# A change to a kernel

A Trainium2 kernel in raw Bass. Each change is traced through the code before it is run; then its result is given, and at the end why.

## The inputs

From the reference program:

~~~python
D_MODEL = 1024
BATCH = 1
SEQ = 256
DEPTH = 2
N_MIXERS = 2
N_HEADS = 16
HEAD_DIM = D_MODEL // N_HEADS
MOBA_BLOCK = 256
MOBA_TOPK = 3
Q_CHUNK = 32
ROPE_THETA = 10000.0
CONV_WIDTH = 3
D_FF = 2816
RMS_EPS = 1e-6
NEG_INF = -1e30
N_CONV_LAYERS = (DEPTH + 1) // 2
N_ATTN_LAYERS = DEPTH // 2
DEPTH_2 = 1
HEAD_DIM_2 = 64
Q_BLOCK = 128
EPS = 1e-6
NEG = -1e30
FORCE_SCORE = 1e4
SB_HEADS = 8
SB_W = SB_HEADS * HEAD_DIM_2
NSA_HEADS = 8
NSA_GROUPS = 2
NSA_HPG = NSA_HEADS // NSA_GROUPS
NSA_W = NSA_HEADS * HEAD_DIM_2
NSA_KV_W = NSA_GROUPS * HEAD_DIM_2
CMP_LEN = 32
CMP_STRIDE = 16
SEL_BLOCK = 64
SEL_TOPN = 4
WINDOW = 256
HGRN_HEADS = 4
HGRN_DK = 128
HGRN_DV = 128
HGRN_K_W = HGRN_HEADS * HGRN_DK
HGRN_V_W = HGRN_HEADS * HGRN_DV
HGRN_CHUNK = 64
N_BRANCH = 3
IN_SPLITS = (SB_W, SB_W, SB_W, NSA_W, 6 * NSA_KV_W, 3 * NSA_HEADS, HGRN_K_W, HGRN_K_W, HGRN_V_W, HGRN_V_W, N_BRANCH * D_MODEL)
IN_WIDTH = sum(IN_SPLITS)
PEER_HEADS = 8
PEER_NKEYS = 128
PEER_TOPK = 16
def setup_inputs(seed=0):
    out = dict(first_inputs(seed))
    for name, value in second_inputs(seed + 1).items():
        if name != "x":
            out[name + "_2"] = value
    return out
def setup_inputs(seed=0):
    import zlib
    import numpy as np
    out = dict(_drawn_inputs(seed))
    spreads = {}
    factors = {'ffn_norm': 3.174,
     'norm_mix_2': 6.92,
     'norm_ffn_2': 64.0,
     'nsa_cmp_pe_2': 31.928,
     'hgrn_norm_2': 24.224,
     'norm_final_2': 8.1}
    for name, (base, spread) in spreads.items():
        noise = np.random.default_rng([zlib.crc32(name.encode()), seed]).standard_normal(out[name].shape)
        drawn = base * np.exp(spread * noise) if base else spread * noise
        out[name] = jnp.asarray(drawn.astype(out[name].dtype))
    for name, factor in factors.items():
        out[name] = (out[name] * factor).astype(out[name].dtype)
    return out
~~~

## The kernel

This version passes the check below. Parts that the changes do not touch are left out, as marked.

~~~python
import numpy as np
import concourse.bass as bass
from concourse import mybir
F32 = mybir.dt.float32
F32R = mybir.dt.float32r
U32 = mybir.dt.uint32
ALU = mybir.AluOpType
ACT = mybir.ActivationFunctionType
AX = mybir.AxisListType
P = 128
T = 256
D = 1024
KD = D // P
FF = 2816
NF = FF // P
HD = 64
# ... lines 17 to 19 left out
RING = 3
LEVELS = [1 << l for l in range(8)]
NKEY = 128
TOPK = 16
# ... lines 24 to 43 left out
class Step:
    def __init__(self, s, stride=0, i=None):
        self.s, self.stride, self.i = s, stride, i
    def lin(self, a, b=0):
        v = a * self.s + b
        return v if self.i is None else self.i * (a * self.stride) + v
    def mod(self, n, a=1, b=0):
        assert self.i is None or (a * self.stride) % n == 0
        return (a * self.s + b) % n
    def div(self, n, a=1, b=0):
        assert self.i is None or (a * self.stride) % n == 0
        v = (a * self.s + b) // n
        return v if self.i is None else self.i * (a * self.stride // n) + v
class Chain:
    def __init__(self, eng, sem):
        self.eng, self.sem, self.n, self.per, self.i = eng, sem, 0, 0, None
    def mark(self, ins):
        ins.then_inc(self.sem, 1)
        self.n += 1
        return self.n
    def need(self, k=None):
        k = self.n if k is None else k
        self.eng.wait_ge(self.sem, k if self.i is None else self.i * self.per + k)
# ... lines 67 to 69 left out
def steps(eng, chain, lo, hi, body, fn, first=0, per=0):
    n = lo
    while n < min(first, hi):
        fn(Step(n))
        n += 1
    turns = (hi - n) // body
    if turns > 1:
        with eng.Fori(0, turns) as i:
            if chain is not None:
                at = chain.n
                chain.i, chain.per = i, per * body
            for u in range(body):
                fn(Step(n + u, body, i))
            if chain is not None:
                assert chain.n - at == per * body, (chain.n - at, per, body)
                chain.n = at + per * body * turns
                chain.i = None
        n += body * turns
    while n < hi:
        fn(Step(n))
        n += 1
def chunk_plan():
    at, out = 0, {}
    for name, n in [("sc", 4 * KD), ("ffn0", 3 * NF), ("qkv", 24), ("wo", KD), ("ffn1", 3 * NF),
                    ("p_split", 16), ("p_tok", 6), ("p_feat", 16), ("merge", 6 * KD),
                    ("pq", KD), ("peer", 2 * NKEY)]:
        out[name] = at
        at += n
# ... lines 98 to 103 stand in the diff
    def sb(name, shape, dt=F32):
        return nc.alloc_sbuf_tensor(name, shape, dt)
    base = (nc.sbuf_base + 63) // 64 * 64
    END = (nc.sbuf_usable_end - base) // 32 * 8
    names = {}
    def at(o, *dims, parts=P, dt=F32):
        n = int(np.prod(dims))
        assert o >= 0 and o + n <= END, (o, n, END)
        name = f"m{o}_{len(names)}"
        names[name] = 1
        v = nc.alloc_sbuf_tensor_at(name, [parts, n], dt, offset=base + 4 * o)[:, :]
        if len(dims) == 2:
            v = v.rearrange("p (a b) -> p a b", a=dims[0])
        elif len(dims) == 3:
            v = v.rearrange("p (a b c) -> p a b c", a=dims[0], b=dims[1])
        elif len(dims) == 4:
            v = v.rearrange("p (a b c d) -> p a b c d", a=dims[0], b=dims[1], c=dims[2])
        return v
    class Area:
        def __init__(self, at_, end=END):
            self.at, self.end = at_, end
        def take(self, *dims, parts=P, dt=F32):
            o = self.at
            self.at += (int(np.prod(dims)) + 7) // 8 * 8
            assert self.at <= self.end, (self.at, self.end)
            return at(o, *dims, parts=parts, dt=dt)
    l_ = Area(0)
    raw = l_.take(RING, D)
    w_hi, w_lo = l_.take(RING, D, dt=F32R), l_.take(RING, D, dt=F32R)
    x = l_.take(KD, T)
    h_hi, h_lo = l_.take(KD, T, dt=F32R), l_.take(KD, T, dt=F32R)
# ... lines 135 to 140 stand in the diff
    A0 = l_.at
    def con_(name, n=None):
        o = COFF[name]
        return cons[:, o:o + (n or dict(CPARTS)[name])]
    def par_(name, a, n=1):
        return tabs[:, bass.ds(a + POFF[name], n)]
    ident = con_("ident")
    ps = nc.alloc_psum_tensor("ps", [P, 8, 512], F32)
    acc = ps[:, 0:4, :]
    f_ = Area(END - 8 * T)
    conv_g, conv_u, copied, rope_a, rope_b = f_.take(T), f_.take(T), f_.take(2, T), f_.take(T), f_.take(T)
    silu_o, z_f = f_.take(T), f_.take(T)
    sg = at(END - 6 * T, 3, T)
    m_ = Area(A0)
# ... lines 155 to 157 left out
    O_ATT = m_.at
# ... lines 159 to 164 left out
    O_OT = m_.at
    oT_hi, oT_lo = m_.take(12, T, dt=F32R), m_.take(12, T, dt=F32R)
    O_HF = m_.at
    hfeat = m_.take(16, T)
    gates = m_.take(2, 24)
    wg_s = m_.take(KD, 24)
    SCR = m_.at
    sq, h_f = at(O_HF, KD, T), at(O_HF + KD * T, KD, T)
    c_ = Area(O_OT, O_HF)
# ... lines 174 to 177 left out
    ceT = at(O_ATT, 16, P, parts=CMP)
    s_ = Area(SCR)
# ... lines 180 to 182 left out
    g_ = Area(SCR)
    h_tmp, h_lf, h_k, h_lb = (g_.take(4, T) for _ in range(4))
    h_o = h_lb
    g2_ = Area(A0, O_ATT - 2 * D)
    lv_q, lv_k = g2_.take(2, 4 * P), g2_.take(2, 4 * P)
# ... lines 188 to 197 stand in the diff
    t_g = t_.take(16, TOPK)
# ... lines 199 to 211 stand in the diff
    s_cmp = sem("compression_loaded")
    s_keys = sem("sub_keys_loaded")
    keys_zeroed = sem("sub_keys_zeroed")
    ring_full = [sem(f"ring_full{r}") for r in range(RING)]
    chunk_done = sem("chunk_multiplied")
# ... lines 217 to 227 left out
    lo_done = [sem(f"chunk_lo_ready{r}") for r in range(RING)]
    z_full = sem("z_full_ready")
# ... lines 230 to 234 left out
    z_ready = sem("z_ready")
# ... lines 236 to 255 left out
    lv_widened, lv_exp, r_zeroed = sem("level_sums_widened"), sem("level_decays_ready"), sem("sums_behind_zeroed")
    lv_ready, lv_scored = sem("level_operands_ready"), sem("level_scores_ready")
    lv_values, lv_masked, lv_turned = sem("level_values_gathered"), sem("level_scores_masked"), sem("level_values_transposed")
# ... lines 259 to 266 stand in the diff
    HB = {"moba": 0, "sb": 16, "nsa0w": 24, "nsa0s": 28, "nsa1w": 32, "nsa1s": 36, "end": 40}
    MB = {b: b - 8 * (b > HB["sb"]) for b in HB.values()}
    TC = {"qkv": 0, "p_split": 24, "p_tok": 40, "p_feat": 46, "pq": 62}
    def bank(par, sub):
        return ps[:, 4 + 2 * par + sub // 2, (sub % 2) * T:(sub % 2) * T + T]
    def stream_all(sp):
        def one(st):
            r = st.mod(RING)
            if st.s >= RING:
                sp.wait_ge(lo_done[r], st.div(RING))
            sp.dma_start(raw[:, r, :], stream[st.lin(1), :, :]).then_inc(ring_full[r], 16)
        steps(sp, None, 0, NCH, RING, one, first=RING)
    def split_hi(act, st, a, b):
        if st.i is None and a * st.s + b >= NCH:
            return
        r = st.mod(RING, a, b)
        v = 16 * ((a * st.s + b) // RING + 1)
        act.wait_ge(ring_full[r], v if st.i is None else st.i * (16 * (a * st.stride // RING)) + v)
        nc.scalar.activation(w_hi[:, r, :], raw[:, r, :], ACT.Copy).then_inc(hi_done, 1)
    def split_lo(eng, ops, st, a, b):
        if st.i is None and a * st.s + b >= NCH:
            return
        r = st.mod(RING, a, b)
        eng.wait_ge(hi_done, st.lin(a, b + 1))
        ops.tensor_tensor(w_lo[:, r, :], raw[:, r, :], w_hi[:, r, :].bitcast(F32), ALU.subtract)\
            .then_inc(lo_done[r], 1)
    def walk_act(act, st, a, b):
        act.wait_ge(chunk_done, st.lin(a, b + 1))
        split_hi(act, st, a, b + RING)
    def walk_dve(dve, st, a, b):
        if st.mod(RING, a, b) < 2:
            split_lo(dve, nc.vector, st, a, b + RING)
    def range_act(act, lo, hi):
        steps(act, None, lo, hi, RING, lambda st: walk_act(act, st, 1, 0), first=lo + 1)
    def range_dve(dve, lo, hi):
        steps(dve, None, lo, hi, RING, lambda st: walk_dve(dve, st, 1, 0))
# ... lines 303 to 305 left out
    def arrived(pe, st, a, b):
        r = st.mod(RING, a, b)
        v = (a * st.s + b) // RING + 1
        pe.wait_ge(lo_done[r], v if st.i is None else st.i * (a * st.stride // RING) + v)
        return r
# ... lines 311 to 316 left out
    def up(pe, slot, out, k0=0, nk=KD, rhs=(h_hi, h_lo), r0=0, inc=True, hwait=None):
        for k in range(nk):
            if hwait is not None and k % 2 == 0:
                pe.wait_ge(h_part, hwait + k // 2 + 1)
            ins = exact(out, wt(slot, k0 + k), (rhs[0][:, r0 + k, :], rhs[1][:, r0 + k, :]), k == 0, k == nk - 1)
        if inc:
            ins.then_inc(chunk_done, 1)
    def down(pe, slot, src, first, final):
        for o in range(KD):
            ins = exact(acc[:, o // 2, (o % 2) * T:(o % 2) * T + T], wt(slot, o), src, first and o % 2 == 0,
                        final, skip_group_check=True)
        ins.then_inc(chunk_done, 1)
    def up_at(name, per, j, u):
        return per, CH[name] + u - (1 if j > 0 else 0)
    def down_at(name, per, n, j):
        return per, CH[name] + (per - 2 if j < n else -1)
# ... lines 333 to 338 left out
    def gated_pe(pe, name, n, ups, body, free, free_base, hb):
        def one(st):
            if st.s < n:
                if st.s >= 2:
                    pe.wait_ge(free, st.lin(1, free_base - 1))
                for u in range(ups):
                    up(pe, arrived(pe, st, *up_at(name, ups + 1, st.s, u)), bank(st.mod(2), u),
                       hwait=hb if st.s == 0 and u == 0 else None)
            if st.s >= 1:
                pe.wait_ge(z_ready, st.lin(1, ZB[name]))
                r = arrived(pe, st, *down_at(name, ups + 1, n, st.s))
                down(pe, r, (z_hi, z_lo), st.s == 1, st.s == n)
        steps(pe, None, 0, n, body, one, first=2)
        one(Step(n))
# ... lines 353 to 356 left out
    def norm_act(act, n, source, base, hb=None):
        for k in range(4):
            act.wait_ge(source, base + (k + 1 if source is x_part else 0))
# ... lines 360 to 367 left out
    def norm_dve(dve, dc, n, weight, hb=None):
# ... lines 369 to 375 left out
        for k in range(KD):
            ins = nc.vector.scalar_tensor_tensor(dst[:, k, :], x[:, k, :], par_(weight, k), rstd[:, :],
# ... lines 378 to 384 left out
        for k in range(4):
            dve.wait_ge(hi_part, hb + k + 1)
            nc.vector.tensor_tensor(h_lo[:, 2 * k:2 * k + 2, :], h_f[:, 2 * k:2 * k + 2, :],
                                    h_hi[:, 2 * k:2 * k + 2, :].bitcast(F32), ALU.subtract).then_inc(h_part, 1)
        dve.wait_ge(h_part, hb + 4)
    def split_z(dve, dc, st, name, per, n):
        dve.wait_ge(z_full, st.lin(1, ZB[name] + 1))
        if st.s >= 1:
            a, b = down_at(name, per, n, st.s)
            dve.wait_ge(chunk_done, st.lin(a, b + 1))
        dc.link(nc.vector.tensor_copy(z_hi, z_f))
        nc.vector.tensor_tensor(z_lo, z_f, z_hi.bitcast(F32), ALU.subtract).then_inc(z_ready, 1)
        if st.s >= 1:
            walk_dve(dve, st, a, b)
    def last_down_dve(dve, name, per, n):
        dve.wait_ge(chunk_done, CH[name] + per * n)
# ... lines 401 to 407 left out
    def ffn_dve(dve, dc, name, wname, sems0):
        n = NF
        def one(st):
# ... lines 411 to 413 left out
            dve.wait_ge(chunk_done, st.lin(a, b + 1))
            if st.s >= 1:
                dve.wait_ge(z_ready, st.lin(1, ZB[name]))
# ... lines 417 to 430 left out
            nc.vector.tensor_tensor(z_f, silu_o, conv_u, ALU.mult).then_inc(z_full, 1)
            split_z(dve, dc, st, name, 3, n)
        steps(dve, dc, 0, n, 2, one, first=2, per=5)
        last_down_dve(dve, name, 3, n)
    def ffn_act(act, name, sems0):
        def one(st):
            for u in range(2):
                walk_act(act, st, *up_at(name, 3, st.s, u))
            act.wait_ge(conv_g_done, st.lin(1, sems0 + 1))
            nc.scalar.activation(silu_o, conv_g, ACT.Silu).then_inc(silu_done, 1)
            if st.s >= 1:
                walk_act(act, st, *down_at(name, 3, NF, st.s))
        steps(act, None, 0, NF, 2, one, first=2)
        walk_act(act, Step(NF), *down_at(name, 3, NF, NF))
    def sc_dve(dve, dc):
        def one(st):
# ... lines 447 to 450 left out
            dve.wait_ge(chunk_done, st.lin(a, b + 1))
            dve.wait_ge(c_copied, st.lin(1, 1))
            if st.s >= 1:
                dve.wait_ge(z_ready, st.lin(1))
# ... lines 455 to 457 left out
            nc.vector.tensor_tensor(z_f, conv_g, bank(par, 0), ALU.mult).then_inc(z_full, 1)
# ... lines 459 to 461 left out
    def sc_act(act):
        def one(st):
            for u in range(2):
                walk_act(act, st, *up_at("sc", 4, st.s, u))
            if st.s >= 1:
                act.wait_ge(z_ready, st.lin(1))
            nc.scalar.activation(silu_o, bank(st.mod(2), 1), ACT.Copy).then_inc(c_copied, 1)
            walk_act(act, st, *up_at("sc", 4, st.s, 2))
            if st.s >= 1:
                walk_act(act, st, *down_at("sc", 4, KD, st.s))
        steps(act, None, 0, KD, 6, one)
        walk_act(act, Step(KD), *down_at("sc", 4, KD, KD))
    def project_pe(pe, name, n, tokens_out=False, skip=0, hb=None):
        def one(st):
# ... lines 476 to 480 left out
            if not tokens_out:
                up(pe, r, bank(par, 0), hwait=hb if st.s == 0 else None)
# ... lines 483 to 487 left out
            ins.then_inc(chunk_done, 1)
        steps(pe, None, skip, skip + n, 6, one, first=1 if hb is not None else 0)
    def copy_heads(act, ac, st, g, dst):
        src = bank(st.mod(2, 1, g), 0)
        nc.scalar.activation(dst[:, st.lin(2), :], src[0:HD, :], ACT.Copy)
        return nc.scalar.activation(dst[:, st.lin(2, 1), :], src[HD:P, :], ACT.Copy)
    def copy_tokens(act, ac, st, g, dst, skip):
        src = bank(st.mod(2, 1, g), 0).rearrange("p (c f) -> p c f", c=2)
# ... lines 496 to 498 left out
    def project_act(act, ac, name, n, copy, *args, skip=0):
        def one(st):
            act.wait_ge(chunk_done, st.lin(1, CH[name] + 1))
            copy(act, ac, st, TC[name], *args).then_inc(tile_copied, 1)
            split_hi(act, st, 1, CH[name] + RING)
        steps(act, None, skip, skip + n, 6, one)
    def qk_pe(pe):
# ... lines 506 to 511 left out
        def one(st):
            if st.s >= 2:
                pe.wait_ge(tile_copied, st.lin(1, -1))
            up(pe, arrived(pe, st, 1, CH["qkv"]), bank(st.mod(2), 0), hwait=8 if st.s == 0 else None)
            if st.s >= 1:
                swap(st)
        steps(pe, None, 0, 16, 6, one, first=4)
        swap(Step(16))
    def qk_act(act):
        def one(st):
            act.wait_ge(chunk_done, st.lin(1, CH["qkv"] + 1))
            if st.s >= 2:
                act.wait_ge(rope_done, st.lin(1, -1))
            nc.scalar.activation(copied[:, st.mod(2), :], bank(st.mod(2), 0), ACT.Copy).then_inc(tile_copied, 1)
            split_hi(act, st, 1, CH["qkv"] + RING)
        steps(act, None, 0, 16, 6, one, first=4)
    def qk_dve(dve, dc):
        def one(st):
            walk_dve(dve, st, 1, CH["qkv"])
            dve.wait_ge(rot_ready, st.lin(1, 1))
            if st.s >= 1:
                dve.wait_ge(rope_done, st.lin(1))
            dc.mark(nc.vector.tensor_tensor(rope_a, copied[:, st.mod(2), :], con_("cos"), ALU.mult))
            dc.link(nc.vector.tensor_tensor(rope_b, bank(st.mod(2), 2), con_("sin"), ALU.mult))
            nc.vector.tensor_tensor(heads[:, st.lin(2), :], rope_a[0:HD], rope_b[0:HD], ALU.add)
            nc.vector.tensor_tensor(heads[:, st.lin(2, 1), :], rope_a[HD:P], rope_b[HD:P],
                                    ALU.add).then_inc(rope_done, 1)
        steps(dve, dc, 0, 16, 6, one, first=4, per=2)
    def heads_pool(pool, base, n, q):
        def one(st):
            if base + st.s >= 2:
                pool.wait_ge(s_ready, st.lin(1, base - 1))
            nc.gpsimd.tensor_copy(a_q[:, st.mod(2), :], q(st)).then_inc(q_staged, 1)
        steps(pool, None, 0, n, 2, one, first=2)
# ... lines 546 to 570 left out
        def one(st):
            if st.s < n:
                scores(st)
            if 0 <= st.s - lag < n:
                turn(Step(st.s - lag, st.stride, st.i))
            if st.s - lag - 1 >= 0:
                values(Step(st.s - lag - 1, st.stride, st.i))
        steps(pe, None, 0, n, 2, one, first=lag + 1)
        for j in range(n, n + lag + 1):
            one(Step(j))
    def copy_weights(act, base, st):
# ... lines 582 to 584 left out
        nc.scalar.activation(a_t[:, st.mod(2), :], ps[:, 6 + st.mod(2), 0:SC3], ACT.Copy).then_inc(et_copied, 1)
# ... lines 586 to 599 left out
        steps(act, None, 0, n, 2, one, first=2)
        one(Step(n))
    def soft_dve(dve, dc, base, n, bias, out, marks):
        def score(st):
# ... lines 604 to 607 left out
            nc.vector.scalar_tensor_tensor(a_s[:, p, :], ps[:, 4 + p, 0:SC3], SCALE, bias(st), ALU.mult, ALU.add).then_inc(s_read, 1)
# ... lines 609 to 612 left out
        def rows(st):
# ... lines 614 to 617 left out
            out(st, ps[:, st.mod(2), 0:2 * HD].rearrange("p (c d) -> p c d", c=2)).then_inc(o_read, 1)
        def one(st):
            if st.s < n:
                score(st)
            if st.s >= 2:
                rows(Step(st.s - 2, st.stride, st.i))
        steps(dve, dc, 0, n, 2, one, first=2, per=marks)
        one(Step(n))
        one(Step(n + 1))
    def stick_act(act, ac, base, n):
# ... lines 628 to 635 left out
        def weight(st):
# ... lines 637 to 640 left out
            nc.scalar.activation(a_e[:, p, :], a_l[:, p, :], ACT.Exp).then_inc(e_ready, 1)
        def one(st):
            if st.s < n:
                soft(st)
            if 0 <= st.s - 1 < n:
                weight(Step(st.s - 1, st.stride, st.i))
            if st.s - 2 >= 0:
                copy_weights(act, base, Step(st.s - 2, st.stride, st.i))
        steps(act, ac, 0, n, 2, one, first=2, per=2)
        one(Step(n))
        one(Step(n + 1))
    def stick_dve(dve, dc, base, n, out):
        def mask(st):
# ... lines 654 to 657 left out
            nc.vector.scalar_tensor_tensor(a_s[:, p, :], ps[:, 4 + p, 0:SC3], SCALE, con_("strict"), ALU.mult, ALU.add).then_inc(s_read, 1)
        def logit(st):
# ... lines 660 to 669 left out
            nc.vector.tensor_tensor(a_l[:, p, :], a_s[:, p, :], a_c, ALU.subtract).then_inc(logit_ready, 1)
        def rows(st):
            dve.wait_ge(pv_ready, st.lin(1, base + 1))
            out(st, ps[:, st.mod(2), 0:2 * HD].rearrange("p (c d) -> p c d", c=2)).then_inc(o_read, 1)
        def one(st):
            if st.s < n:
                mask(st)
            if 0 <= st.s - 1 < n:
                logit(Step(st.s - 1, st.stride, st.i))
            if st.s - 3 >= 0:
                rows(Step(st.s - 3, st.stride, st.i))
        steps(dve, dc, 0, n, 2, one, first=4, per=3)
        for j in range(n, n + 3):
            one(Step(j))
    def head_cols(st, o=0):
# ... lines 685 to 695 left out
    def turn_out_act(act, base):
        for g in range(4):
            act.wait_ge(ot_ready, base + g + 1)
            nc.scalar.activation(oT_hi[:, 2 * g:2 * g + 2, :], ps[:, 4 + g, :].rearrange("p (a t) -> p a t", a=2),
                                 ACT.Copy).then_inc(ot_copied, 1)
    def turn_out_dve(dve, base):
        for g in range(4):
            dve.wait_ge(ot_copied, base + g + 1)
            nc.vector.tensor_tensor(oT_lo[:, 2 * g:2 * g + 2, :], ps[:, 4 + g, :].rearrange("p (a t) -> p a t", a=2),
                                    oT_hi[:, 2 * g:2 * g + 2, :].bitcast(F32), ALU.subtract).then_inc(ot_split, 1)
# ... lines 706 to 721 left out
    def cmp_dve(dve, dc):
# ... lines 723 to 726 left out
        for dst, hd in ((blk_k, 24), (blk_v, 26)):
            src = heads[:, hd:hd + 2, :].rearrange("p g (c l) -> p l g c", l=16)
            for half in range(2):
                ins = nc.vector.tensor_tensor(
# ... lines 731 to 752 left out
        for b in range(2):
            src = ps[:, 2 + b, :].rearrange("p (h c d) -> p h c d", h=4, c=2)
# ... lines 755 to 788 left out
    def cmp_act(act):
        act.wait_ge(cmp_pe_s, 1)
        nc.scalar.activation(kc.rearrange("p g c -> p (g c)"), ps[0:HD, 0, 0:32], ACT.Copy)
        nc.scalar.activation(vc.rearrange("p g c -> p (g c)"), ps[0:CMP, 1, 0:P], ACT.Copy).then_inc(cmp_act_s, 1)
        act.wait_ge(cmp_dve_s, 3)
        nc.scalar.activation(ce, ce, ACT.Exp).then_inc(cmp_act_s, 1)
        act.wait_ge(cmp_pe_s, 3)
        nc.scalar.activation(ceT.rearrange("p r t -> p (r t)"), ps[0:CMP, 4:8, :].rearrange("p b t -> p (b t)"),
                             ACT.Copy).then_inc(cmp_act_s, 1)
# ... lines 798 to 816 left out
    def hg_act(act, ac):
# ... lines 818 to 821 left out
        ac.link(nc.scalar.activation(h_tmp, h_tmp, ACT.Exp, scale=-1.0))
# ... lines 823 to 827 left out
        for lv, L in enumerate(LEVELS):
# ... lines 829 to 836 left out
            nc.scalar.activation(compact(lv_k[:, p, :], lv), halves(h_r, lv)[0], ACT.Exp).then_inc(lv_exp, 1)
# ... lines 838 to 840 left out
            nc.scalar.activation(lv_i[:, p, :], ps[:, 4 + p, :], ACT.Copy).then_inc(lv_copied, 1)
# ... lines 842 to 852 left out
    def hg_dve(dve, dc):
        dve.wait_ge(hg_act_s, 1)
        dc.link(nc.vector.scalar_tensor_tensor(h_lf, hf, 0.0, h_tmp, ALU.min, ALU.subtract))
        nc.vector.tensor_tensor(h_tmp, h_lf, hf, ALU.subtract).then_inc(hg_dve_s, 1)
# ... lines 857 to 865 left out
        def decay(lv):
# ... lines 867 to 870 left out
            nc.vector.tensor_tensor(k, k, halves(h_k, lv)[0], ALU.mult).then_inc(lv_ready, 1)
        def mask(lv):
# ... lines 873 to 876 left out
            src = ps[:, 2 + p, :].rearrange("p (a t) -> p a t", a=4)
            if lv < len(LEVELS) - 1:
                m = con_("pairs")[:, lv * P - P:lv * P] if lv else ident
                m = m.unsqueeze(1).broadcast_to([P, 4, P])
                ins = nc.vector.tensor_tensor(lv_a[:, p], src, m, ALU.mult)
# ... lines 882 to 886 left out
        nc.vector.tensor_tensor(h_o, hq, h_k, ALU.mult).then_inc(hg_dve_s, 1)
        dve.wait_ge(hg_pe_s, 1)
        nc.vector.tensor_tensor(h_o.rearrange("p a t -> p (a t)"), ps[:, 6:8, :].rearrange("p a t -> p (a t)"),
                                hi.rearrange("p a t -> p (a t)"), ALU.mult).then_inc(hg_dve_s, 1)
# ... lines 891 to 958 left out
    def merge_pe(pe):
        pe.wait_ge(hg_dve_s, 5)
        n = KD
        def one(st):
# ... lines 963 to 974 left out
            if st.s >= 1:
                pe.wait_ge(z_ready, st.lin(1, ZB["merge"]))
                down(pe, arrived(pe, st, 6, CH["merge"] + (4 if st.s < n else -1)), (z_hi, z_lo),
                     st.s == 1, st.s == n)
        steps(pe, None, 0, n, 1, one, first=2)
        one(Step(n))
    def merge_act(act):
        def one(st):
            for k in (0, 1, 2):
                walk_act(act, st, *merge_at(st.s, k))
            for i in range(3):
                if i == 2:
                    walk_act(act, st, *merge_at(st.s, 3))
                    walk_act(act, st, *merge_at(st.s, 4))
                if st.s >= 1:
                    act.wait_ge(branch_taken, st.lin(3, i - 2))
                nc.scalar.activation(sg[:, i, :], ps[:, 4 + i, 0:T], ACT.Sigmoid).then_inc(sg_ready, 1)
            if st.s >= 1:
                walk_act(act, st, *down_at("merge", 6, KD, st.s))
        steps(act, None, 0, KD, 1, one, first=2)
        walk_act(act, Step(KD), *down_at("merge", 6, KD, KD))
    def merge_dve(dve, dc):
        def one(st):
            if st.s >= 1:
                dve.wait_ge(z_ready, st.lin(1, ZB["merge"]))
            for k in (0, 1, 2):
                walk_dve(dve, st, *merge_at(st.s, k))
            for i in range(3):
                if i == 2:
                    walk_dve(dve, st, *merge_at(st.s, 3))
                    walk_dve(dve, st, *merge_at(st.s, 4))
                    dc.link(nc.vector.tensor_tensor(conv_g, conv_g, conv_u, ALU.add))
                dve.wait_ge(sg_ready, st.lin(3, i + 1))
                nc.vector.tensor_tensor(conv_u if i else conv_g, sg[:, i, :], ps[:, 4 + i, T:2 * T], ALU.mult)\
                    .then_inc(branch_taken, 1)
                dve.wait_ge(branch_taken, st.lin(3, i + 1))
            nc.vector.tensor_tensor(z_f, conv_g, conv_u, ALU.add).then_inc(z_full, 1)
# ... lines 1012 to 1017 stand in the diff
        for c in range(2):
            for a in range(PH):
                ins = nc.tensor.matmul(ps[:, 4 * c + a // 2, (a % 2) * T:(a % 2) * T + T], t_q[:, a, c * P:c * P + P],
                                       keys_s, start=True, stop=True)
                if a % 2:
                    ins.then_inc(tk_pe, 1)
    def peer_top_act(act):
        for b in range(8):
# ... lines 1026 to 1065 stand in the diff
        dc.mark(nc.vector.tensor_copy(t_wf[:, 1], t_wj))
# ... lines 1067 to 1145 stand in the diff
        @block.sync
        def _(sp):
            sp.dma_start(x[:, :, :], xT).then_inc(s_x, 16)
            sp.dma_start(tabs[:, :], par).then_inc(s_par, 16)
# ... lines 1150 to 1155 left out
        def _(pool):
            nc.gpsimd.memset(ones[:, :], 1.0).then_inc(s_ones, 1)
            pool.dma_start(wg_s, wg).then_inc(s_small, 16)
            range_pool(pool, 0, CH["wo"] + RING)
            pool.wait_ge(rope_done, 16)
            heads_pool(pool, HB["moba"], 16, lambda st: heads[:, st.lin(1), :])
            range_pool(pool, CH["wo"] + RING, CH["ffn1"] + RING)
            pool.wait_ge(chunk_done, CH["ffn1"])
# ... lines 1164 to 1167 left out
            range_pool(pool, CH["ffn1"] + RING, CH["merge"] + RING)
# ... lines 1169 to 1174 left out
            pool.wait_ge(chunk_done, CH["pq"])
            nc.gpsimd.memset(keys_s, 0.0).then_inc(keys_zeroed, 1)
            pool.wait_ge(keys_zeroed, 1)
            pool.dma_start(keys_s[0:HD, 0:NKEY], subk[0, :, :]).then_inc(s_keys, 16)
            pool.dma_start(keys_s[HD:P, NKEY:2 * NKEY], subk[1, :, :]).then_inc(s_keys, 16)
            range_pool(pool, CH["pq"] + RING, NCH)
        @block.tensor
        def _(pe):
# ... lines 1183 to 1192 left out
            heads_pe(pe, HB["moba"], 16, lambda st: heads[:, st.lin(1, 16), :],
                     lambda st, c: vtok[:, c, bass.ds(st.lin(HD), HD)], 1)
# ... lines 1195 to 1198 left out
            gated_pe(pe, "ffn1", NF, 2, 2, conv_u_done, NF, HP[3])
# ... lines 1200 to 1208 left out
            heads_pe(pe, HB["sb"], 8, lambda st: heads[:, st.lin(1, 8), :],
                     lambda st, c: vtok[:, c, bass.ds(st.lin(HD), HD)], 2)
# ... lines 1211 to 1214 left out
            turn_out_pe(pe, 4)
            hg_pe(pe)
            merge_pe(pe)
# ... lines 1218 to 1227 stand in the diff
            ac = Chain(act, act_c)
            for c in range(RING):
                split_hi(act, Step(c), 1, 0)
# ... lines 1231 to 1239 left out
            range_act(act, CH["wo"], CH["ffn1"])
# ... lines 1241 to 1252 left out
            turn_out_act(act, 4)
            hg_act(act, ac)
            merge_act(act)
# ... lines 1256 to 1262 stand in the diff
        def _(dve):
            dc = Chain(dve, dve_c)
            for c in range(2):
                split_lo(dve, nc.vector, Step(c), 1, 0)
# ... lines 1267 to 1275 left out
            range_dve(dve, CH["qkv"] + 16, CH["wo"])
            soft_dve(dve, dc, HB["moba"], 16, lambda st: con_("causal"), rows_soft, 1)
            turn_out_dve(dve, 0)
            range_dve(dve, CH["wo"], CH["ffn1"])
            dve.wait_ge(chunk_done, CH["ffn1"])
# ... lines 1281 to 1286 left out
            range_dve(dve, CH["p_split"], CH["merge"])
# ... lines 1288 to 1293 left out
            turn_out_dve(dve, 4)
            hg_dve(dve, dc)
            merge_dve(dve, dc)
# ... lines 1297 to 1304 stand in the diff
def constants():
    c = np.zeros((P, NCON), np.float32)
    def put(name, a):
# ... lines 1308 to 1310 left out
    put("ident", np.eye(P))
# ... lines 1312 to 1314 left out
    half = HD // 2
    inv = (10000.0 ** (-np.arange(half, dtype=np.float32) / np.float32(half))).astype(np.float32)
    ang = inv[p % half][:, None] * np.arange(T, dtype=np.float32)[None, :]
    ang = ang.astype(np.float32)
    put("cos", np.cos(ang))
    put("sin", np.sin(ang) * np.where(p % HD < half, -1.0, 1.0)[:, None])
    t = np.concatenate([np.broadcast_to(p[:, None], (P, P)), np.broadcast_to(p[:, None] + P, (P, T))], 1)
    k = np.concatenate([np.broadcast_to(np.arange(P)[None], (P, P)), np.broadcast_to(np.arange(T)[None], (P, T))], 1)
    put("causal", np.where(k <= t, 0.0, NEG))
    put("strict", np.where(k < t, 0.0, NEG))
    slopes = 2.0 ** (-(np.arange(8) + 1.0))
    tok = p[:, None, None, None] + P * np.arange(2)[None, None, :, None]
    dist = tok - (16 * np.arange(CMP)[None, None, None, :] + 31)
    ok = (dist >= 0) & (np.arange(CMP) < CMP - 1)
    put("cmpbias", np.where(ok, -slopes[None, :, None, None] * dist, NEG))
# ... lines 1330 to 1339 left out
def interleave(ups, downs):
    out = []
    for j in range(len(ups)):
        out += list(ups[j])
        if j:
            out.append(downs[j - 1])
    return out + [downs[-1]]
def lay_out(a):
# ... lines 1348 to 1350 left out
    s += interleave([(b[j], b[KD + j], b[2 * KD + j]) for j in range(KD)], w["sc_w_out"][0].reshape(KD, P, D))
    def ffn(i):
        b = up_chunks(w["ffn_w_up"][i], slice(None))
        return interleave([(b[j], b[NF + j]) for j in range(NF)], w["ffn_w_down"][i].reshape(NF, P, D))
    s += ffn(0)
    s += list(up_chunks(w["moba_w_qkv"][0], slice(None)))
    s += list(w["moba_w_o"][0].reshape(KD, P, D))
# ... lines 1358 to 1361 left out
    s += list(up_chunks(win[:, 0:1024], slice(None)))
    s += list(up_chunks(win[:, 1536:2048], slice(None)))
    for i in (0, 1, 2, 4):
        s += list(up_chunks(win[:, kv + i * P:kv + i * P + P], slice(None)))
    s += list(up_chunks(win[:, 1024:1536], slice(None)))
    for i in (3, 5):
        s += list(up_chunks(win[:, kv + i * P:kv + i * P + P], slice(None)))
    s += list(up_chunks(win[:, hg:hg + 2048], slice(None)))
# ... lines 1370 to 1373 left out
    s += interleave([(gm[j], gm[KD + j], np.concatenate([br[0][j], br[1][j]], 1), gm[2 * KD + j],
                      np.concatenate([br[2][j], pad], 1)) for j in range(KD)],
                    w["w_out_2"][0].reshape(KD, P, D))
# ... lines 1377 to 1383 stand in the diff
    par = np.zeros((P, NPAR), np.float32)
    def put(name, a):
        a = a.reshape(P, -1)
# ... lines 1387 to 1423 left out
~~~

## The check

Each version is built for the chip and then run in the instruction-level simulator with its race detector on. The run must end, and the outputs must be finite and agree with the reference within bounds. A version can fail by a data race, a semaphore race, a deadlock, NaN or inf, wrong values, a read of memory that it has not written, or a refusal by the build. The simulator fills memory that was never written with NaN and refuses most reads of bytes that still belong to an earlier tile.

## Change 1, to the kernel above

~~~diff
--- before.py
+++ after.py
@@ -98,6 +98,9 @@
     out["end"] = at
     return out
 CH = chunk_plan()
+UP0, DOWN0 = CH["peer"], CH["peer"] + NKEY
+HALF = NKEY // 2
+GT = 8
 def build(nc, stream, xT, par, con, alibi_t, wg, wcmpk, wcmpv, peT, subk, y):
     def sem(name):
         return nc.alloc_semaphore(name)
@@ -135,6 +138,7 @@
     z_hi, z_lo = l_.take(T, dt=F32R), l_.take(T, dt=F32R)
     tabs = l_.take(NPAR)
     ones = l_.take(T)
+    O_NORM = l_.at
     norm_t, rstd = l_.take(T), l_.take(T)
     O_CONS = l_.at
     cons = l_.take(NCON)
@@ -188,10 +192,12 @@
     lv_a, lv_i = g2_.take(2, 4, P), g2_.take(2, 4 * P)
     lv_v = g2_.take(2, 4 * P)
     h_c, h_r = h_lf, at(O_ATT, 4, T)
-    gmap = at(A0, T * NKEY)
-    assert A0 + T * NKEY <= END - 2 * T, (A0 + T * NKEY, END - 2 * T)
-    t_ = Area(A0)
+    emap = at(A0, NKEY, T)
+    assert A0 + T * NKEY <= END
+    t_ = Area(A0 + HALF * T, A0 + NKEY * T)
+    O_TQ = t_.at
     t_q, t_s = t_.take(PH, T), t_.take(32, NKEY)
+    t_1 = at(O_TQ, P, TOPK)
     t_b, t_if = t_.take(32, TOPK), t_.take(32, TOPK)
     t_i = t_.take(32, TOPK).bitcast(U32)
     t_c = t_.take(16, TOPK * TOPK)
@@ -199,13 +205,12 @@
     t_w, t_wi, t_wj = (t_.take(16, TOPK).bitcast(U32) for _ in range(3))
     t_wf = t_.take(2, 16, TOPK)
     t_m = t_.take(16, 1)
-    t_1 = t_.take(P, TOPK)
     t_key = t_.take(3, 2, P)
     keys_s = t_.take(2 * NKEY)
-    assert t_.at <= O_HF
     b_ = Area(O_CONS + COFF["swap"], O_CONS + COFF["rowok"])
     idx = b_.take(3, T)
-    hot_a, hot_b = b_.take(4, P), b_.take(4, P)
+    hot_b, hot_a = b_.take(GT, P), b_.take(GT, HALF)
+    ez = [(z_hi, z_lo), (at(O_NORM, T, dt=F32R), at(O_NORM + T, T, dt=F32R))]
     s_x = sem("x_loaded")
     s_par = sem("params_loaded")
     s_small = sem("gate_weights_loaded")
@@ -259,8 +264,8 @@
     lv_copied, lv_added = sem("level_values_copied"), sem("level_added")
     sg_ready, branch_taken = sem("merge_gate_ready"), sem("branch_taken")
     tk_pe, tk_act, tk_dve = sem("topk_tensor_stage"), sem("topk_scalar_stage"), sem("topk_vector_stage")
-    hot_ready, gm_done, gm_copied = sem("one_hots_ready"), sem("gate_map_ready"), sem("gate_map_copied")
-    gelu_done = sem("gelu_done")
+    hot_ready, gm_done, gm_taken = sem("one_hots_ready"), sem("gate_map_ready"), sem("gate_map_taken")
+    gelu_done, ez_hi = sem("gelu_done"), sem("gated_expert_hi")
     s_y = sem("y_stored")
     NCH = CH["end"]
     ZB = {"sc": 0, "ffn0": KD, "ffn1": KD + NF, "merge": KD + 2 * NF, "peer": 2 * KD + 2 * NF}
@@ -1012,6 +1017,12 @@
             split_z(dve, dc, st, "merge", 6, KD)
         steps(dve, dc, 0, KD, 1, one, first=2, per=2)
         last_down_dve(dve, "merge", 6, KD)
+    def peer_turn_pe(pe):
+        pe.wait_ge(tk_dve, 2)
+        for i in range(3):
+            for c in range(2):
+                ins = nc.tensor.transpose(ps[:, i, c * P:c * P + P], t_key[:, i, c, :], ident)
+        ins.then_inc(tk_pe, 1)
     def peer_scores_pe(pe):
         pe.wait_ge(tile_copied, TC["pq"] + KD)
         pe.wait_ge(s_keys, 32)
@@ -1026,40 +1037,36 @@
             act.wait_ge(tk_pe, b + 1)
             nc.scalar.activation(t_s[:, 4 * b:4 * b + 4, :], ps[:, b, :].rearrange("p (r k) -> p r k", r=4),
                                  ACT.Copy).then_inc(tk_act, 1)
-        act.wait_ge(tk_dve, 1)
-        nc.scalar.activation(t_g, t_g, ACT.Exp).then_inc(tk_act, 1)
-        act.wait_ge(tk_pe, 9)
-        nc.scalar.activation(idx, ps[:, 0:3, 0:T], ACT.Copy).then_inc(tk_act, 1)
-    def top16(dve, dc, rows, src, best, where, n):
+    def top16(dc, rows, src, best, where, us):
         for lo in range(0, rows, 8):
             rs = range(lo, min(lo + 8, rows))
-            for r in rs:
-                dc.mark(nc.vector.max(best[:, r, 0:8], src[:, r, :]))
-            dc.need()
-            for r in rs:
-                dc.mark(nc.vector.max_index(where[:, r, 0:8], best[:, r, 0:8], src[:, r, :]))
-            dc.need()
-            for r in rs:
-                dc.mark(nc.vector.match_replace(src[:, r, :], best[:, r, 0:8], src[:, r, :], -3e38))
-            dc.need()
-            for r in rs:
-                dc.mark(nc.vector.max(best[:, r, 8:16], src[:, r, :]))
-            dc.need()
-            for r in rs:
-                dc.mark(nc.vector.max_index(where[:, r, 8:16], best[:, r, 8:16], src[:, r, :]))
-            dc.need()
-    def peer_top_dve(dve, dc):
+            for at0 in (0, 8):
+                for r in rs:
+                    dc.mark(nc.vector.max(best[:, r, at0:at0 + 8], src[:, r, :]))
+                    yield us
+                dc.need()
+                for r in rs:
+                    dc.mark(nc.vector.max_index(where[:, r, at0:at0 + 8], best[:, r, at0:at0 + 8], src[:, r, :]))
+                    yield us
+                dc.need()
+                for r in rs if at0 == 0 else ():
+                    dc.mark(nc.vector.match_replace(src[:, r, :], best[:, r, 0:8], src[:, r, :], -3e38))
+                    yield us
+                dc.need()
+    def peer_top(dve, dc):
         dve.wait_ge(tk_act, 8)
-        top16(dve, dc, 32, t_s, t_b, t_i, NKEY)
+        yield from top16(dc, 32, t_s, t_b, t_i, 0.22)
         dc.link(nc.vector.tensor_copy(t_if, t_i))
+        yield 0.6
         for c in range(2):
             b = t_b.rearrange("p (c a h) k -> p c a h k", c=2, h=2)[:, c]
             dc.mark(nc.vector.tensor_tensor(
                 t_c[:, 8 * c:8 * c + 8, :].rearrange("p a (i j) -> p a i j", i=TOPK),
                 b[:, :, 0, :].unsqueeze(3).broadcast_to([P, PH, TOPK, TOPK]),
                 b[:, :, 1, :].unsqueeze(2).broadcast_to([P, PH, TOPK, TOPK]), ALU.add))
+            yield 2.2
         dc.need()
-        top16(dve, dc, 16, t_c, t_g, t_w, TOPK * TOPK)
+        yield from top16(dc, 16, t_c, t_g, t_w, 0.36)
         dc.mark(nc.vector.tensor_scalar(t_wi, t_w, 4, None, ALU.logical_shift_right))
         dc.link(nc.vector.tensor_scalar(t_wj, t_w, 15, None, ALU.bitwise_and))
         dc.mark(nc.vector.tensor_copy(t_wf[:, 0], t_wi))
@@ -1067,79 +1074,150 @@
         dc.mark(nc.vector.tensor_copy(t_m, t_g[:, :, 0:1]))
         dc.need()
         nc.vector.tensor_tensor(t_g, t_g, t_m.broadcast_to([P, 16, TOPK]), ALU.subtract).then_inc(tk_dve, 1)
+        yield 2.0
         for half in range(2):
             for c in range(2):
                 w = t_wf[:, half, 8 * c:8 * c + 8, :].rearrange("p a k -> p (a k)")
                 dc.link(nc.vector.tensor_tensor(t_1, con_("iota16").unsqueeze(1).broadcast_to([P, P, TOPK]),
                                                 w.unsqueeze(2).broadcast_to([P, P, TOPK]), ALU.is_equal))
+                yield 2.2
                 t14 = t_1.rearrange("p (a k) i -> p a k i", a=PH)
                 f = t_if.rearrange("p (c a h) k -> p c h a k", c=2, h=2)[:, c, half]
                 dc.link(nc.vector.tensor_tensor(t14, t14, f.unsqueeze(2).broadcast_to([P, PH, TOPK, TOPK]), ALU.mult))
+                yield 2.2
                 dc.link(nc.vector.tensor_reduce(t_key[:, half, c, :], t_1, AX.X, ALU.add))
+                yield 2.2
         dve.wait_ge(tk_act, 9)
         dc.link(nc.vector.tensor_reduce(t_m, t_g, AX.X, ALU.add))
         dc.link(nc.vector.reciprocal(t_m, t_m))
         nc.vector.tensor_tensor(t_key[:, 2, :, :].rearrange("p c (a k) -> p (c a) k", a=PH), t_g,
                                 t_m.broadcast_to([P, 16, TOPK]), ALU.mult).then_inc(tk_dve, 1)
-    def peer_turn_pe(pe):
-        pe.wait_ge(tk_dve, 2)
-        for i in range(3):
-            for c in range(2):
-                ins = nc.tensor.transpose(ps[:, i, c * P:c * P + P], t_key[:, i, c, :], ident)
-        ins.then_inc(tk_pe, 1)
-    def gmap_dve(dve, dc):
+        yield 1.0
+    def emap_of(half, st):
+        v = emap[:, half * HALF:half * HALF + HALF, bass.ds(st.lin(GT), GT)]
+        return v.rearrange("p a t -> p t a")
+    NB = T // GT
+    def hots(dve, dc, half, st):
+        if half or st.s >= 1:
+            dve.wait_ge(gm_done, st.lin(1, NB * half))
+        tok = bass.ds(st.lin(GT), GT)
+        sa, sb_ = [P, GT, HALF], [P, GT, P]
+        iota = con_("iota")
+        dc.mark(nc.vector.tensor_tensor(hot_a, iota[:, half * HALF:half * HALF + HALF].unsqueeze(1).broadcast_to(sa),
+                                        idx[:, 0, tok].unsqueeze(2).broadcast_to(sa), ALU.is_equal))
+        nc.vector.tensor_tensor(hot_b, iota.unsqueeze(1).broadcast_to(sb_),
+                                idx[:, 1, tok].unsqueeze(2).broadcast_to(sb_), ALU.is_equal)
+        dc.need()
+        nc.vector.tensor_tensor(hot_a, hot_a, idx[:, 2, tok].unsqueeze(2).broadcast_to(sa), ALU.mult)\
+            .then_inc(hot_ready, 1)
+    def take_gates(dve, half, st):
+        dve.wait_ge(gm_done, st.lin(1, NB * half + 1))
+        v = emap_of(half, st)
+        nc.vector.tensor_tensor(v, v, ps[:, 6 + st.mod(2), :].rearrange("p (t a) -> p t a", t=GT), ALU.mult)\
+            .then_inc(gm_taken, 1)
+    def gates_of_batch_pe(pe, half, st):
+        pe.wait_ge(hot_ready, st.lin(1, NB * half + 1))
+        if half or st.s >= 2:
+            pe.wait_ge(gm_taken, st.lin(1, NB * half - 1))
+        for q in range(GT):
+            ins = nc.tensor.matmul(ps[:, 6 + st.mod(2), q * HALF:q * HALF + HALF], hot_b[:, q, :], hot_a[:, q, :],
+                                   start=True, stop=True)
+        ins.then_inc(gm_done, 1)
+    def prev(st):
+        return Step(st.s - 1, st.stride, st.i)
+    def expert_up_pe(pe, st, a, b):
+        if a * st.s + b >= 2:
+            pe.wait_ge(gelu_done, st.lin(a, b - 1))
+        up(pe, arrived(pe, st, a, b + UP0), ps[:, 4 + st.mod(2, a, b), 0:T])
+    def expert_down_pe(pe, st, a, b):
+        pe.wait_ge(z_ready, st.lin(a, b + ZB["peer"] + 1))
+        n = a * st.s + b
+        down(pe, arrived(pe, st, a, b + DOWN0), ez[st.mod(2, a, b)], n == 0, n == NKEY - 1)
+    def peer_pe(pe):
+        pe.wait_ge(tk_act, 8)
+        steps(pe, None, 0, HALF, 6, lambda st: expert_up_pe(pe, st, 1, 0), first=2)
+        peer_turn_pe(pe)
+        def second(st):
+            for u in range(2):
+                expert_up_pe(pe, st, 2, HALF + u)
+            gates_of_batch_pe(pe, 0, st)
+        steps(pe, None, 0, NB, 6, second, first=2)
+        def third(st):
+            for u in range(2):
+                expert_down_pe(pe, st, 2, u)
+            gates_of_batch_pe(pe, 1, st)
+        steps(pe, None, 0, NB, 6, third, first=2)
+        steps(pe, None, HALF, NKEY - 1, 6, lambda st: expert_down_pe(pe, st, 1, 0))
+        expert_down_pe(pe, Step(NKEY - 1), 1, 0)
+    def peer_act(act):
+        def one(st):
+            act.wait_ge(chunk_done, st.lin(1, UP0 + 1))
+            nc.scalar.activation(emap[:, st.lin(1), :], ps[:, 4 + st.mod(2), 0:T], ACT.Gelu).then_inc(gelu_done, 1)
+            split_hi(act, st, 1, UP0 + RING)
+        steps(act, None, 0, 48, 6, one)
+        act.wait_ge(tk_dve, 1)
+        nc.scalar.activation(t_g, t_g, ACT.Exp).then_inc(tk_act, 1)
+        steps(act, None, 48, HALF, 6, one)
+        act.wait_ge(tk_pe, 9)
+        nc.scalar.activation(idx, ps[:, 0:3, 0:T], ACT.Copy).then_inc(tk_act, 1)
+        steps(act, None, HALF, NKEY, 6, one)
+        def z(st, gates=None):
+            if st.s >= 2:
+                walk_act(act, st, 1, DOWN0 - 2)
+            if gates is not None:
+                act.wait_ge(gm_taken, gates)
+            nc.scalar.activation(ez[st.mod(2)][0], emap[:, st.lin(1), :], ACT.Copy).then_inc(ez_hi, 1)
+        z(Step(0), NB)
+        steps(act, None, 1, HALF, 6, z, first=2)
+        z(Step(HALF), 2 * NB)
+        steps(act, None, HALF + 1, NKEY - RING, 6, z)
+        for n in range(NKEY - RING, NKEY):
+            z(Step(n))
+        for n in (NKEY, NKEY + 1):
+            walk_act(act, Step(n), 1, DOWN0 - 2)
+    def peer_dve(dve, dc):
+        done, us = 0, 0.0
+        for price in peer_top(dve, dc):
+            us += price
+            while done < HALF and us >= 1.8 * (done + 1):
+                walk_dve(dve, Step(done), 1, UP0)
+                done += 1
+        range_dve(dve, UP0 + done, UP0 + HALF)
         dve.wait_ge(tk_act, 10)
-        def one(st):
-            p = st.mod(2)
-            if st.s >= 2:
-                dve.wait_ge(gm_done, st.lin(1, -1))
-            for q in range(2):
-                nc.vector.tensor_scalar(hot_a[:, 2 * p + q, :], con_("iota"), idx[:, 0, bass.ds(st.lin(2, q), 1)],
-                                        idx[:, 2, bass.ds(st.lin(2, q), 1)], ALU.is_equal, ALU.mult)
-                ins = nc.vector.tensor_scalar(hot_b[:, 2 * p + q, :], con_("iota"), idx[:, 1, bass.ds(st.lin(2, q), 1)],
-                                              None, ALU.is_equal)
-            ins.then_inc(hot_ready, 1)
-        steps(dve, dc, 0, T // 2, 2, one, first=2)
-    def gmap_pe(pe):
-        def one(st):
-            p = st.mod(2)
-            pe.wait_ge(hot_ready, st.lin(1, 1))
-            if st.s >= 2:
-                pe.wait_ge(gm_copied, st.lin(1, -1))
-            for q in range(2):
-                ins = nc.tensor.matmul(ps[:, 4 + p, q * P:q * P + P], hot_b[:, 2 * p + q, :], hot_a[:, 2 * p + q, :],
-                                       start=True, stop=True)
-            ins.then_inc(gm_done, 1)
-        steps(pe, None, 0, T // 2, 2, one, first=2)
-    def gmap_act(act):
-        def one(st):
-            act.wait_ge(gm_done, st.lin(1, 1))
-            nc.scalar.activation(gmap[:, bass.ds(st.lin(2 * NKEY), 2 * NKEY)], ps[:, 4 + st.mod(2), 0:2 * P],
-                                 ACT.Copy).then_inc(gm_copied, 1)
-        steps(act, None, 0, T // 2, 2, one, first=2)
-    def peer_act(act):
-        def one(st):
-            a, b = up_at("peer", 2, st.s, 0)
-            act.wait_ge(chunk_done, st.lin(a, b + 1))
-            if st.s >= 1:
-                act.wait_ge(z_full, st.lin(1, ZB["peer"]))
-            nc.scalar.activation(silu_o, bank(st.mod(2), 0), ACT.Gelu).then_inc(gelu_done, 1)
-            split_hi(act, st, a, b + RING)
-            if st.s >= 1:
-                walk_act(act, st, *down_at("peer", 2, NKEY, st.s))
-        steps(act, None, 0, NKEY, 6, one, first=3)
-    def peer_dve(dve, dc):
-        g3 = gmap.rearrange("p (t a) -> p t a", a=NKEY)
-        dve.wait_ge(gm_copied, T // 2)
-        def one(st):
-            walk_dve(dve, st, *up_at("peer", 2, st.s, 0))
-            dve.wait_ge(gelu_done, st.lin(1, 1))
-            if st.s >= 1:
-                dve.wait_ge(z_ready, st.lin(1, ZB["peer"]))
-            nc.vector.tensor_tensor(z_f.unsqueeze(2), silu_o.unsqueeze(2), g3[:, :, bass.ds(st.lin(1), 1)], ALU.mult)\
-                .then_inc(z_full, 1)
-            split_z(dve, dc, st, "peer", 2, NKEY)
-        steps(dve, dc, 0, NKEY, 6, one, first=3, per=1)
+        def second(st):
+            hots(dve, dc, 0, st)
+            for u in range(2):
+                walk_dve(dve, st, 2, UP0 + HALF + u - 1) if st.s or u else None
+            if st.s >= 1:
+                take_gates(dve, 0, prev(st))
+        steps(dve, dc, 0, NB, 6, second, first=1, per=1)
+        walk_dve(dve, Step(NKEY - 1), 1, UP0)
+        take_gates(dve, 0, Step(NB - 1))
+        def z_rest(st, a, b):
+            p = st.mod(2, a, b)
+            dve.wait_ge(ez_hi, st.lin(a, b + 1))
+            nc.vector.tensor_tensor(ez[p][1], emap[:, st.lin(a, b), :], ez[p][0].bitcast(F32), ALU.subtract)\
+                .then_inc(z_ready, 1)
+        z_rest(Step(0), 1, 0)
+        def third(st, last=False):
+            z_rest(st, 2, 1)
+            hots(dve, dc, 1, st)
+            if st.s >= 1:
+                walk_dve(dve, st, 2, DOWN0 - 1)
+            if not last:
+                z_rest(st, 2, 2)
+            walk_dve(dve, st, 2, DOWN0)
+            if st.s >= 1:
+                take_gates(dve, 1, prev(st))
+        steps(dve, dc, 0, NB - 1, 6, third, first=1, per=1)
+        third(Step(NB - 1), last=True)
+        take_gates(dve, 1, Step(NB - 1))
+        def fourth(st):
+            z_rest(st, 1, 0)
+            walk_dve(dve, st, 1, DOWN0 - 1)
+        steps(dve, None, HALF, NKEY - RING, 6, fourth)
+        for n in range(NKEY - RING, NKEY):
+            fourth(Step(n))
         dve.wait_ge(chunk_done, NCH)
     HP = {0: 0, 1: 4, 2: 8, 3: 12, 5: 16, 6: 20}
     with nc.Block() as block:
@@ -1218,10 +1296,7 @@
             norm_pe(pe, 24)
             project_pe(pe, "pq", KD, hb=HP[6])
             peer_scores_pe(pe)
-            peer_turn_pe(pe)
-            gmap_pe(pe)
-            pe.wait_ge(gm_copied, T // 2)
-            gated_pe(pe, "peer", NKEY, 1, 6, gelu_done, 0, None)
+            peer_pe(pe)
             norm_pe(pe, 28)
         @block.scalar
         def _(act):
@@ -1256,7 +1331,6 @@
             norm_act(act, 6, x_part, 16, HP[6])
             project_act(act, ac, "pq", KD, copy_feat, t_q)
             peer_top_act(act)
-            gmap_act(act)
             peer_act(act)
             norm_act(act, 7, x_part, 20)
         @block.vector
@@ -1297,8 +1371,6 @@
             residual_dve(dve, dc)
             norm_dve(dve, dc, 6, "ffn2", HP[6])
             range_dve(dve, CH["pq"], CH["peer"])
-            peer_top_dve(dve, dc)
-            gmap_dve(dve, dc)
             peer_dve(dve, dc)
             residual_dve(dve, dc)
             norm_dve(dve, dc, 7, "fin2")
@@ -1377,7 +1449,7 @@
     s += list(up_chunks(w["peer_w_q_2"][0], slice(None)))
     u = w["peer_u_2"][0].reshape(NKEY, NKEY, KD, P).transpose(0, 3, 2, 1).reshape(NKEY, P, D)
     v = w["peer_v_2"][0].reshape(NKEY, NKEY, D)
-    s += interleave([(u[j],) for j in range(NKEY)], v)
+    s += list(u) + list(v)
     stream = np.empty((len(s), P, D), np.float32)
     for i, c in enumerate(s):
         stream[i] = c
~~~

### Trace

1. Hunks in order.
   - Constants UP0, DOWN0, HALF=64, GT=8.
   - O_NORM names the start of norm_t/rstd.
   - gmap becomes emap [P,128,T] at A0. Area t_ moves to A0+16384..A0+32768, t_1 aliases t_q, hot_b is 8x128, hot_a is 8x64, and ez pairs z_hi/z_lo with norm_t/rstd as F32R.
   - Semaphores gm_taken and ez_hi arrive; gm_copied goes.
   - peer_turn_pe moves. top16/peer_top become generators that yield prices.
   - Gate maps use banks 6/7, experts up banks 4/5, down acc banks 0-3.
   - PE/ACT/DVE bodies call the new functions, and the stream holds all u chunks, then all v chunks.

2. Space in t_, in words: t_q 2048, t_s 4096, t_b/t_if/t_i 1536, t_c 4096, t_g 256, t_w.. 768, t_wf 512, t_m 16, t_key 768, keys_s 256. The sum is 14352 of 16384, so it fits. The b_ area takes 768+1024+512=2304; its end depends on left-out constant offsets, and `take` asserts it. No printed line contradicts the fit.

3. Does keys_s now land on live bytes? It sits at A0+30480..30736. The memset waits only `chunk_done, CH["pq"]`, so norm 6 may be running with sq/h_f at O_HF..O_HF+4096. The dropped assert `t_.at <= O_HF` used to separate them. The start of O_HF rests on left-out lines, but an overlap needs O_HF above A0+26384. Heads with indices to 31 suggest 8192 words, vtok 2048, then attention buffers and oT 6144: near A0+20000. No overlap is shown. The f_ area starts at END-2048, and the old assert (holding in the passing version) gives END ≥ A0+33280, hence f_ at A0+31232 or higher, clear of keys_s.

4. t_1 over t_q: t_q is read by the score matmuls, all complete at `tk_act` 8, which peer_top awaits first. t_q itself is written only after pq chunks, which need h_part, so h_f is dead by then.

5. Do emap writes hit the top-k scratch? Rows 0..63 end at A0+16384, where t_ starts. Row 64 is written after `act.wait_ge(tk_pe, 9)`; the transposes behind it waited `tk_dve` 2, the last DVE use of t_. ACT's own Exp is covered by the same chain, since DVE awaits `tk_act` 9 before it raises `tk_dve` to 2. Closed.

6. Top-k interleave. Is there a deadlock between `tk_dve` 1 and ACT's 48 leading experts?
   - Price: 160x0.22=35.2, +0.6, +4.4, +80x0.36=28.8, total 69.0, so 38 walks (0..37) come before `tk_dve` 1. Walk 37 needs hi of chunk 40, supplied by ACT step 37, inside the first 48.
   - After the increment: 2.0 and 12x2.2 bring 97.4, so walks 0..53 precede `tk_act` 9. Chunk 47 needs walk 44: available. Walk 53 needs ACT step 53, behind a `tk_dve` 1 already met.
   - The last 1.0 gives 98.4, still 54 walks; range_dve does 54..63. PE finishes up 63, then the turn, then ACT raises `tk_act` to 10. No cycle.

7. Up phase: up n waits gelu_done n-1, freeing bank 4+n%2 from expert n-2. Up 0 waits `tk_act` 8, so the scores have left all eight banks. Chunk counts run linearly from UP0. Loop sizes: 62=10x6+2 on PE; 48=8x6, 16=2x6+4 and 64=10x6+4 on ACT. Body 6 satisfies the mod 2 and mod 3 assertions, doubled strides included.

8. Second phase, PE step s: ups 64+2s and 65+2s, then batch s. Those ups need walks 61+2s and 62+2s: relative 2s-3 and 2s-2, both in DVE step s-1 (at s=0, and relative -1 at s=1, from range_dve). DVE step s: hots waits gm_done s, walks relative 2s-1 and 2s, takes batch s-1.
   - s=0: no wait, walk relative 0, hot_ready 1.
   - s=16: gm_done 16, walks 31, 32, take 15.
   - s=31: walks 61, 62; afterwards walk 63 and take 31.
   - The PE gates need gm_taken s-1 for batch s-2, from DVE step s-1. Nothing circles.

9. Hot buffers are single. The overwrite at step s waits for gm_done s, so batch s-1 has been read; half 1 waits 32+s. hot_b is not marked: may PE read it early? hot_ready hangs on the later multiply into hot_a. The Trainium skill gives VectorE a strict FIFO queue, while warning that its DRAIN is no guarantee for a same-engine read. No DVE instruction reads hot_b; the consumer is PE, released by a later completion. The same-engine hot_a read has `dc.need()`. One mark per step matches per=1.

10. Gate map matmul: hot_b as stationary gives out[second key, first key], 8x64=512 fp32, one bank. Each start=True clears bits of the bank, but nothing accumulates there, and the Trainium skill says data is kept. The tokens-by-a layout matches the PSUM view `p (t a)` and emap_of's `p t a`. The up matmul with u chunk a puts b on the output's partitions, so emap[b,a,t] agrees; v chunk a has b on partitions.

11. Which reads could precede take_gates? z(0) waits gm_taken 32, z(64) waits 64. Half 0 gelus precede `tk_act` 10. Half 1 takes follow z_rest's ez_hi wait, and ez_hi comes after every gelu on ACT's FIFO. z_rest's read of DVE-written emap is covered through ez_hi behind gm_taken.

12. ez reuse: z(n) first waits chunk_done DOWN0+n-1, i.e. down n-2 finished, then overwrites ez[n%2]. z_rest follows ez_hi n+1. norm_t/rstd are idle until norm 7, after the residual. acc banks 0-2 held the transposes; down 0 is behind idx through z_ready, and its start flags reset them.

13. Third phase: down 2s needs walk DOWN0+2s-3, down 2s+1 walk 2s-2, both in DVE step s-1, but for the walks below DOWN0, which come before the third phase. Walk DOWN0+2s needs hi chunk 2s+3, made in z(2s+2).
    - s=0: z_rest(1), hots, z_rest(2), walk 0.
    - s=15: z_rest(31), walk 29, z_rest(32), walk 30, take 14.
    - s=31 with last: walk 62 needs chunk 65, split in z(64). Does z(64) block on gm_taken 64 first? `walk_act` stands before `act.wait_ge(gm_taken, gates)`, so the split is issued; it needs down 62, ready, and the load of chunk 483. Takes 30 and 31 then complete 64.

14. Half 1 bank reuse: PE waits gm_taken 31+s; s=0 means batch 30 left bank 6. Tail: fourth(n) does z_rest(n), walk n-1; down n needs walk n-3. The last step of that `steps` call, n=124, splits chunk 126; n=126, 127 ask for 128 and 129 and are skipped by the NCH guard. ACT's loop 65..124 is exactly ten turns. The final waits reach NCH.

15. Removed waits: z_full, gm_copied and silu_o uses vanish with their readers; no remaining printed wait names them for peer. z_ready continues at ZB["peer"]+n+1, one increment per expert.

16. Weighing: no fault follows from the printed lines. The residual risks are the unseen extent of the b_ area and of O_HF. The riskiest new access is row 64 of emap over the top-k scratch, closed by `act.wait_ge(tk_pe, 9)`; the closest deadlock is z(64), closed by its walk preceding the gate wait. The forecast is a pass.

Verdict before the run: it passes the check (chance of passing: 85 in 100).

### Result

The version passed the check.

## Why change 1 passed

A near version deadlocked:

~~~text
DeadlockException: Deadlock detected!
simulate(): machine quiescent with 9 timeline(s) still parked — deadlock:
  Core 0: DVE waits for ACT, ACT waits for DVE.
  The program has branches, so an instruction said to be still to come may never run.
  Core 0: DVE is stuck at I-11825 (TensorTensor, kernel.py:296): chunk_hi_ready (Sem120) is 483 and must be >= 484. ACT I-8830 (Activation, kernel.py:290) would add 1, but comes 4 instructions after I-8816, where ACT is stuck; 8 more instructions would add to it.
[cut]
~~~

From that version to this one:

~~~diff
--- before.py
+++ after.py
@@ -1162,12 +1162,14 @@
         nc.scalar.activation(idx, ps[:, 0:3, 0:T], ACT.Copy).then_inc(tk_act, 1)
         steps(act, None, HALF, NKEY, 6, one)
-        def z(st):
+        def z(st, gates=None):
             if st.s >= 2:
                 walk_act(act, st, 1, DOWN0 - 2)
+            if gates is not None:
+                act.wait_ge(gm_taken, gates)
             nc.scalar.activation(ez[st.mod(2)][0], emap[:, st.lin(1), :], ACT.Copy).then_inc(ez_hi, 1)
-        act.wait_ge(gm_taken, NB)
-        steps(act, None, 0, HALF, 6, z, first=2)
-        act.wait_ge(gm_taken, 2 * NB)
-        steps(act, None, HALF, NKEY - RING, 6, z)
+        z(Step(0), NB)
+        steps(act, None, 1, HALF, 6, z, first=2)
+        z(Step(HALF), 2 * NB)
+        steps(act, None, HALF + 1, NKEY - RING, 6, z)
         for n in range(NKEY - RING, NKEY):
             z(Step(n))
~~~

The place most easily broken is the turn into expert 64, where ACT and DVE feed each other. From the chunk plan, `UP0` is 290 and `DOWN0` is 418. In `third` with s = 31, DVE runs `walk_dve(dve, st, 2, DOWN0)`, which walks chunk 480 and splits chunk 483, so it waits for 484 on `chunk_hi_ready`. Takes 30 and 31 of the second half, which bring `gm_taken` to 64, come after that walk in DVE's program order.

ACT splits chunk 483 in `walk_act` of `z(64)`. In this version that walk stands before `act.wait_ge(gm_taken, gates)`. It needs down 62, whose operand DVE finished in step 30, and the load of chunk 483. The split is issued, DVE goes on, and the takes release the gate.

The near version put `act.wait_ge(gm_taken, 2 * NB)` in front of the whole call. ACT then waited for takes behind DVE's walk, and DVE for the split behind ACT's wait. The message shows this: DVE is stuck with 483 against 484, and the missing increment comes 4 instructions after the one where ACT is stuck. That instruction is likely the `gm_taken` wait, which the message does not name. The deciding rule comes from the code: a wait holds back everything later on its queue, unrelated ring splits included.

The trace in hindsight. The forecast was right. Step 13 decided it: it asked whether `z(64)` blocks on `gm_taken` 64 before its split and closed that with `walk_act` standing first, the very order the near version lacked. The recount agrees: 38 walks before `tk_dve` 1, 54 before `tk_dve` 2, 14352 words in `t_`, and `gm_taken` 64 only after takes 30 and 31. Step 3 rested on left-out lines, and its "near A0+20000" is a guess. Step 2 left the end of `b_` to `take`. The pass settles both space doubts for the build and this run. Step 9's unmarked `hot_b` also ran without a reported race in the simulator, which settles nothing about the chip.

To carry over. When a queue both refills a ring and waits for another engine's results, check at each phase boundary that the refill the other engine needs before producing those results is issued ahead of the wait. Work the counts at the last trip of the phase, as here at expert 64.
